# A change to a kernel

A Trainium2 kernel in Tile for eight cores. Each change is traced through the code before it is run; then its result is given, and at the end why.

## The inputs

From the reference program:

~~~python
D_MODEL = 1024
BATCH = 1
SEQ = 256
DEPTH = 2
N_MIXERS = 2
N_FOX = (DEPTH + 1) // 2
N_HGRN = DEPTH // 2
FOX_HEADS = 16
FOX_HEAD_DIM = D_MODEL // FOX_HEADS
FOX_BLOCK_Q = 128
HGRN_EXPAND = 128
HGRN_HEADS = D_MODEL // HGRN_EXPAND
HGRN_CHUNK = 64
D_FF = ((8 * D_MODEL // 3 + 127) // 128) * 128
N_SUB = 3
EPS = 1e-6
kernel_name = "fox_hgrn2_macaron_adaln_hybrid"
_drawn_inputs = setup_float32
def setup_float32(seed: int = 0) -> dict:
    key = jax.random.key(0)
    ks = jax.random.split(key, 16)
    D, F = D_MODEL, D_FF
    return {
        "x": _normal(ks[0], (BATCH, SEQ, D), 1.0),
        "c": _normal(ks[1], (BATCH, D), 1.0),
        "ada_w": _normal(ks[2], (DEPTH, D, N_SUB * 3 * D), D ** -0.5),
        "ada_b": _normal(ks[3], (DEPTH, N_SUB * 3 * D), 0.02),
        "norm_g": 1.0 + _normal(ks[4], (DEPTH, N_SUB, D), 0.02),
        "ffn_w_up": _normal(ks[5], (DEPTH, 2, D, 2 * F), D ** -0.5),
        "ffn_w_down": _normal(ks[6], (DEPTH, 2, F, D), F ** -0.5),
        "fox_w_in": _normal(ks[7], (N_FOX, D, 4 * D + FOX_HEADS), D ** -0.5),
        "fox_b_f": 2.0 + _normal(ks[8], (N_FOX, FOX_HEADS), 0.5),
        "fox_w_out": _normal(ks[9], (N_FOX, D, D), D ** -0.5),
        "hgrn_w_in": _normal(ks[10], (N_HGRN, D, 4 * D), D ** -0.5),
        "hgrn_norm_g": 1.0 + _normal(ks[11], (N_HGRN, D), 0.02),
        "hgrn_w_out": _normal(ks[12], (N_HGRN, D, D), D ** -0.5),
        "hgrn_lb_logits": _normal(ks[13], (DEPTH, D), 0.5),
        "final_norm_g": 1.0 + _normal(ks[14], (D,), 0.02),
    }
def setup_float32(seed=0):
    import zlib
    import numpy as np
    out = dict(_drawn_inputs(seed))
    spreads = {}
    factors = {}
    for name, (base, spread) in spreads.items():
        noise = np.random.default_rng([zlib.crc32(name.encode()), seed]).standard_normal(out[name].shape)
        drawn = base * np.exp(spread * noise) if base else spread * noise
        out[name] = __import__('jax').numpy.asarray(drawn.astype(out[name].dtype))
    for name, factor in factors.items():
        out[name] = (out[name] * factor).astype(out[name].dtype)
    return out
def setup_inputs():
    return {k: jnp.asarray(v).astype(jnp.bfloat16) for k, v in setup_float32(0).items()}
~~~

## The kernel

This version passes the check below. Parts that the changes do not touch are left out, as marked.

~~~python
import numpy as np
import ml_dtypes
from concourse import mybir, bass
from concourse.tile import TileContext
BF = mybir.dt.bfloat16
F32 = mybir.dt.float32
F32R = mybir.dt.float32r
AF = mybir.ActivationFunctionType
OP = mybir.AluOpType
AX = mybir.AxisListType
ALL8 = ("core_a", "core_b", "hbm")
EPS = 1e-6
FT = [128, 128, 96]
def input_shard_spec():
    return {
        "x": (None, None, ALL8),
        "c": (None, ALL8),
        "ada_w": (None, ALL8, None),
        "norm_g": (None, None, ALL8),
        "ffn_w_down": (None, None, ALL8, None),
        "fox_b_f": (None, ALL8),
        "fox_w_out": (None, ALL8, None),
# ... lines 23 to 27 left out
def _tables():
    bf = ml_dtypes.bfloat16
    i = np.arange(128)
    ident = np.eye(128, dtype=np.float32)
# ... lines 32 to 36 left out
    for l in range(7):
        B = 2 ** (l + 1)
# ... lines 39 to 53 left out
def kernel(tc: TileContext, ins: dict, outs: list) -> None:
# ... lines 55 to 57 left out
    ins = {k: v[tuple(slice(None) for _ in v.shape)] for k, v in ins.items()}
# ... lines 59 to 61 left out
    V, S, G, P, SP = nc.vector, nc.scalar, nc.gpsimd, nc.tensor, nc.sync
# ... lines 63 to 74 left out
    with pool_cm as sb, ps_cm as ps, man:
        def T(shape, dt, name, bufs=1, tag=None):
            return sb.tile(shape, dt, name=name, tag=tag or name, bufs=bufs)
        def PS(shape, tag, dt=F32):
            return ps.tile(shape, dt, name=tag, tag=tag, bufs={"up": 3, "y": 2, "sm": 3}[tag])
# ... lines 80 to 84 left out
        w_hq = T([128, 8, 2, 128], BF, "whq")
        w_hv = T([128, 8, 2, 128], BF, "whv")
        w_ho = T([128, 1024], BF, "who")
        tabA = T([128, 4, 128], BF, "tabA")
        tabB = T([128, 9, 128], F32R, "tabB")
        tabBb = T([128, 9, 128], BF, "tabBb")
        tabC = T([128, 8, 128], BF, "tabC")
        ident, tri, stri, cmask = (tabA[:, k, :] for k in range(4))
# ... lines 93 to 95 left out
        u_rc = [u_b[s % 2] for s in range(7)]
        a_rc = [a_b[s % 2] for s in range(6)]
        s_rc = [s_b[s % 2] for s in range(7)]
# ... lines 99 to 101 left out
        def load(dst, src, pace=0):
            i = SP.dma_start(out=dst, in_=src)
            if pace and len(last_dma) >= pace:
                tc.add_manual_dep(
                    i.ins,
                    last_dma[-pace].ins.name,
                    mybir.DependencyInfo(mybir.DependencyClass.Sync, mybir.DependencyReason.DATA),
                    reason="pace",
                )
            last_dma.append(i)
        def pslice(w):
            return bass.ds(pid * w, w)
        ada_t = {}
        def load_ada(s):
            t = T([128, 3072], BF, f"ada{s}", bufs=3, tag="ada")
            ada_t[s] = t
            l, sub = divmod(s, 3)
            for hf in range(4):
                load(
                    t[:, hf * 768 : (hf + 1) * 768],
                    ins["ada_w"][l, :, sub * 3072 + hf * 768 : sub * 3072 + (hf + 1) * 768],
                    pace=PACE[0],
                )
        def load_up(n):
            l, e = divmod(n, 2)
            src = ins["ffn_w_up"][l, e].rearrange("(k p) f -> p k f", p=128)
            for kk in range(4):
                for j in range(2):
                    load(
                        w_up[n][:, kk * 2 : kk * 2 + 2, j, :],
                        src[:, kk * 2 : kk * 2 + 2, bass.ds(pid * 352 + j * 2816, 352)],
                        pace=PACE[0],
                    )
        def load_dn(n):
            l, e = divmod(n, 2)
            for i in range(3):
                load(w_dn[n][: FT[i], i, :], ins["ffn_w_down"][l, e, i * 128 : i * 128 + FT[i], :], pace=PACE[0])
        def load_fox():
            src = ins["fox_w_in"][0].rearrange("(k p) f -> p k f", p=128)
            for dst, j in ((w_fq[:, :, 0, :], 0), (w_fq[:, :, 1, :], 1), (w_fv[:, :, 0:128], 2), (w_fq[:, :, 2, :], 3)):
                for kk in range(2):
                    r = slice(kk * 4, kk * 4 + 4)
                    load(dst[:, r, :], src[:, r, bass.ds(pid * 128 + j * 1024, 128)], pace=PACE[0])
            load(w_fv[:, :, 128:130], src[:, :, bass.ds(pid * 2 + 4096, 2)], pace=PACE[0])
            load(w_fo[:], ins["fox_w_out"][0], pace=PACE[0])
        def load_hgrn():
            src = ins["hgrn_w_in"][0].rearrange("(k p) f -> p k f", p=128)
            for dst, j in ((w_hq[:, :, 0, :], 0), (w_hv[:, :, 0, :], 1), (w_hv[:, :, 1, :], 2), (w_hq[:, :, 1, :], 3)):
                for kk in range(2):
                    r = slice(kk * 4, kk * 4 + 4)
                    load(dst[:, r, :], src[:, r, bass.ds(pid * 128 + j * 1024, 128)], pace=PACE[0])
            load(w_ho[:], ins["hgrn_w_out"][0], pace=PACE[0])
        PACE = [0]
# ... lines 155 to 160 left out
        S.dma_start(out=ccol[:], in_=ins["c"].rearrange("o p -> p o"))
        S.dma_start(out=xin[:], in_=ins["x"][0].rearrange("(h t) d -> t h d", h=2))
        S.dma_start(out=tabA[:].rearrange("p a b -> p (a b)"), in_=d_a[:, :])
        S.dma_start(out=rows[18:24, :], in_=ins["norm_g"].rearrange("l s d -> (l s) d"))
        S.dma_start(out=rows2[2:4, :], in_=ins["hgrn_lb_logits"])
        S.dma_start(out=rows2[0:1, :], in_=ins["final_norm_g"].rearrange("(o d) -> o d", o=1))
        S.dma_start(out=rows2[1:2, :], in_=ins["hgrn_norm_g"])
# ... lines 168 to 183 left out
        load_ada(4)
        load(tabC[:].rearrange("p a b -> p (a b)"), d_c[:, :], pace=PACE[0])
        load_hgrn()
        load_ada(5)
        load_up(3)
        load_dn(3)
        with tc.collective(replica_groups=[list(range(8))], shared_outs=shared, sems=48) as cc:
            sem_i = [0]
            def send(dst, src, acquire, **kw):
                sem = cc.sems[sem_i[0]]
                sem_i[0] += 1
                inc = cc.remote_dma_broadcast_einops(dst, src, remote_sem=sem, **kw)
                cc.wait_inc(sem, inc, acquire=[acquire])
            AG = "R p f -> S p R f"
            A2A = "R p S f -> S p R f"
            SSP = "R p f -> S (R p) f"
# ... lines 200 to 202 left out
            V.memset(ones128[:], 1.0 / 128)
            ones8 = T([8, 128], F32, "ones8")
            V.memset(ones8[:], 1.0 / 1024)
            onesr = T([128, 128], F32R, "onesr")
            V.memset(onesr[:].bitcast(F32), 1.0)
            mhalf = T([128, 1], F32, "mhalf")
            V.memset(mhalf[:], -0.5)
            epsc = T([128, 1], F32, "epsc")
            V.memset(epsc[:], EPS)
            xT = T([128, 2, 128], F32, "xT")
            cond = T([128, 1], BF, "cond")
            ce = T([128, 1], F32, "ce")
            S.activation(ce[:], ccol[:], AF.Exp, scale=-1.0)
            V.tensor_scalar(ce[:], ce[:], 1.0, None, OP.add)
            V.reciprocal(ce[:], ce[:])
            V.tensor_tensor(cond[:], ccol[:], ce[:], OP.mult)
            cols = T([128, 24], F32, "cols")
            cols2 = T([128, 4], F32, "cols2")
            px = PS([128, 2, 128], "up", BF)
            for h in range(2):
                P.transpose(px[:, h, :], xin[:, h, :], ident)
            V.tensor_copy(xT[:], px[:])
            gp = [T([128, 1], F32, f"gp{s}") for s in range(6)]
            gate = [T([128, 1], F32, f"gate{s}") for s in range(6)]
            shf = [T([128, 1], F32, f"shf{s}") for s in range(6)]
            def mods_mm(s):
                pm = PS([128, 24], "sm")
                for j in range(3):
                    for b in range(8):
                        k = j * 8 + b
                        P.matmul(
                            pm[:, k : k + 1], ada_t[s][:, k * 128 : (k + 1) * 128], cond[:], start=True, stop=True
                        )
                ms = T([128, 8, 3], F32, "msend", bufs=2)
                S.activation(ms[:].rearrange("p b j -> p j b"), pm[:].rearrange("p (j b) -> p j b", j=3), AF.Copy)
                send(m_rc[s][:], ms[:], m_rc[s][:], rearrange=A2A)
            def mods_fin(s):
                mod = T([128, 3], F32, "mod", bufs=2)
                V.tensor_reduce(mod[:], m_rc[s][:].rearrange("p r j -> p j r"), AX.X, OP.add)
                V.tensor_tensor(mod[:], mod[:], cols[:, s * 3 : s * 3 + 3], OP.add)
                V.tensor_scalar(gp[s][:], mod[:, 1:2], 1.0, cols[:, 18 + s : 19 + s], OP.add, OP.mult)
                V.tensor_scalar(gate[s][:], mod[:, 2:3], 1.0 if s in (1, 4) else 0.5, None, OP.mult)
                V.tensor_copy(shf[s][:], mod[:, 0:1])
            idf = T([128, 128], F32, "idf")
            G.tensor_copy(idf[:], ident)
            lb = T([128, 1], F32, "lb")
            oml = T([128, 1], F32, "oml")
            lnoml = T([128, 1], F32, "lnoml")
            lbrow = T([128, 128], F32, "lbrow")
            def lb_setup():
                pr = PS([128, 4], "sm", BF)
                P.transpose(pr[:], rows2[:], tabA[0:4, 0, 0:4])
                V.tensor_copy(cols2[:], pr[:])
                lbt = T([128, 4], F32, "lbt")
                V.tensor_tensor(lbt[:, 0:1], cols2[:, 2:3], cols2[:, 3:4], OP.max)
                V.tensor_scalar(lbt[:, 1:3], cols2[:, 2:4], lbt[:, 0:1], None, OP.subtract)
                S.activation(lbt[:, 1:3], lbt[:, 1:3], AF.Exp)
                V.tensor_tensor(lbt[:, 3:4], lbt[:, 1:2], lbt[:, 2:3], OP.add)
                V.reciprocal(lbt[:, 3:4], lbt[:, 3:4])
                V.tensor_tensor(lb[:], lbt[:, 2:3], lbt[:, 3:4], OP.mult)
                V.tensor_tensor(oml[:], lbt[:, 1:2], lbt[:, 3:4], OP.mult)
                S.activation(lnoml[:], oml[:], AF.Ln)
                lbB = T([128, 128], F32, "lbB")
                V.tensor_copy(lbB[:], lb[:].to_broadcast([128, 128]))
                return lbB
            def lb_setup2(lbB):
                plb = PS([128, 128], "sm")
                P.matmul(plb[:], lbB[:], idf[:], start=True, stop=True)
                V.tensor_copy(lbrow[:], plb[:])
            def norm_send(s, h):
                u = T([128, 129], BF, "u", bufs=4)
                if s < 6:
                    V.tensor_scalar(u[:, 0:128], xT[:, h, :], gp[s][:], None, OP.mult)
                    n = 128
                    if h == 0:
                        V.tensor_copy(u[:, 128:129], shf[s][:])
                        n = 129
                    send(u_rc[s][h][:, :, 0:n], u[:, 0:n], u_rc[s][h][:], repeat=AG)
                else:
                    V.tensor_scalar(u[:, 0:128], xT[:, h, :], cols2[:, 0:1], None, OP.mult)
                    pt = PS([128, 128], "sm", BF)
                    P.transpose(pt[:], u[:, 0:128], ident)
                    ut = T([128, 128], BF, "ut", bufs=2)
                    V.tensor_copy(ut[:], pt[:])
                    send(u_rc[s][h][:, :, 0:128], ut[:], u_rc[s][h][:], repeat=AG)
            def norm_sq(s, h):
                sq = T([128, 128], BF, "sq", bufs=4)
                S.activation(sq[:], xT[:, h, :], AF.Square)
                sqs[s, h] = sq
            sqs = {}
            def ss_send(s, h):
                sq = sqs[s, h]
                pq = PS([1, 128], "sm")
                P.matmul(pq[:], onesb[:, 0:1], sq[:], start=True, stop=True)
                ss = T([1, 128], F32, "ss", bufs=4)
                S.activation(ss[:], pq[:], AF.Copy)
                send(s_rc[s][h][:], ss[:], s_rc[s][h][:], repeat=SSP)
            def reduce_x(s, h):
                py = PS([128, 128], "sm")
                for r in range(8):
                    P.matmul(py[:], ident, a_rc[s][h][:, r, :], start=r == 0, stop=r == 7)
                V.scalar_tensor_tensor(xT[:, h, :], py[:], gate[s][:], xT[:, h, :], OP.mult, OP.add)
            def Ra(s, h):
                if s > 0:
                    reduce_x(s - 1, h)
                norm_send(s, h)
                norm_sq(s, h)
            def R(s, h):
                Ra(s, h)
                ss_send(s, h)
            def rstd_c(s, h):
                pm = PS([128, 1], "sm")
                P.matmul(pm[:], s_rc[s][h][:], ones8[:, 0:1], start=True, stop=True)
                r0 = T([128, 1], F32, "rstd0", bufs=2)
                V.tensor_scalar(r0[:], pm[:], EPS, None, OP.add)
                r = T([128, 1], F32, "rstdc", bufs=2)
                G.tensor_tensor(r[:], r0[:], mhalf[:], OP.pow)
                dg = T([128, 128], F32R, "rdiag", bufs=2)
                S.activation(dg[:], idf[:], AF.Copy, scale=r[:, 0:1])
                return r, dg
            def rstd_b(dg):
                pm = PS([128, 128], "sm")
                P.matmul(pm[:], onesr[:], dg[:], start=True, stop=True)
                r = T([128, 128], F32, "rstd", bufs=2)
                S.activation(r[:], pm[:], AF.Copy)
                return r
            bias_u = {}
            def U(s, h, n, hook, pre, post):
                hid = T([128, 3, 128], BF, "hid", bufs=2)
                N = 129 if h == 0 else 128
                urc = u_rc[s][h]
                pus = []
                def mm(i, j):
                    nf = FT[i]
                    if j == 0:
                        pus.append(PS([128, 2, 129], "up"))
                    for k in range(8):
                        P.matmul(
                            pus[i][:nf, j, 0:N],
                            w_up[n][:, k, j, i * 128 : i * 128 + nf],
                            urc[:, k, 0:N],
                            start=k == 0,
                            stop=k == 7,
                        )
# ... lines 347 to 361 left out
                def act2(i):
                    nf = FT[i]
                    t, sl = ts[i]
                    V.scalar_tensor_tensor(
                        hid[:nf, i, :], t[:nf, 1, :], bias_u[i][:nf, 1:2], sl[:nf], OP.add, OP.mult
                    )
# ... lines 368 to 409 left out
                return hid
            def D(s, h, parts, scale=None):
                ys = T([128, 8, 128], BF, "ys", bufs=2)
                py = [PS([128, 4, 128], "y") for _ in range(2)]
                for i, (w, a) in enumerate(parts):
                    for q in range(2):
                        for j in range(4):
                            c0 = (q * 4 + j) * 128
                            P.matmul(
                                py[q][:, j, :],
                                w[:, c0 : c0 + 128],
                                a,
                                start=i == 0 and j == 0,
                                stop=i == len(parts) - 1,
                                skip_group_check=True,
                            )
                if scale is not None:
                    sc = scale[:].unsqueeze(1).to_broadcast([128, 4, 128])
                    V.tensor_tensor(ys[:, 0:4, :], py[0][:], sc, OP.mult)
                    V.tensor_tensor(ys[:, 4:8, :], py[1][:], sc, OP.mult)
                else:
                    S.activation(ys[:, 0:4, :], py[0][:], AF.Copy)
                    V.tensor_copy(ys[:, 4:8, :], py[1][:])
                send(a_rc[s][h][:], ys[:], a_rc[s][h][:], rearrange=A2A)
            def ffn(s, h, n, hook, pre=None, post=None):
                hid = U(s, h, n, hook, pre, post)
                D(s, h, [(w_dn[n][: FT[i], i, :], hid[: FT[i], i, :]) for i in range(3)])
            def bias_tok(urc, w, width, extra=None):
                pb = PS([1, width], "sm")
                for k in range(8):
                    P.matmul(pb[:], urc[:, k, 128:129], w(k), start=k == 0, stop=k == 7 and extra is None)
                if extra is not None:
                    P.matmul(pb[:], onesb[0:1, 0:1], extra, start=False, stop=True)
                row = T([1, width], F32R, f"brow{width}")
                S.activation(row[:], pb[:], AF.Copy)
                return row
            def bias_tok2(row, width):
                pb = PS([128, width], "sm")
                P.matmul(pb[:], onesr[0:1, :], row[:], start=True, stop=True)
                bt = T([128, width], F32, f"btok{width}")
                S.activation(bt[:], pb[:], AF.Copy)
                return bt
            def feat(pf, i, urc, h, w):
                N = 129 if h == 0 else 128
                for k in range(8):
                    P.matmul(pf[:, i, 0:N], w(k), urc[:, k, 0:N], start=k == 0, stop=k == 7)
            def sigm(o, z):
                S.activation(o, z, AF.Exp, scale=-1.0)
                S.activation(o, o, AF.Ln, bias=1.0)
                S.activation(o, o, AF.Exp, scale=-1.0)
            fx = {}
            def fox1(s, h, hook):
                urc = u_rc[s][h]
                if h == 0:
# ... lines 464 to 504 left out
                if h == 0:
                    S.activation(b3[:, 2:3], pf[:, 2, 128:129], AF.Copy)
                vt = T([128, 128], BF, f"fv{h}")
                V.scalar_tensor_tensor(vt[:], pt[:, 0:128], rc[:], bt[:, 0:128], OP.mult, OP.add)
                fx["v", h] = vt
                V.tensor_tensor(t3[:, 2], pf[:, 2, 0:128], rb[:], OP.mult)
                fx["k", h] = 128 * (h + 1)
                sg = T([128, 128], F32, "fsg", bufs=2)
                fx["a", h] = t3, qT, sg
            def fox2(s, h):
                K = fx["k", h]
                t3, qT, sg = fx["a", h]
                b3, kT = fx["b3"], fx["kT"]
                sc = [PS([128, 256], "up") for _ in range(2)]
                for hd in range(2):
                    r0 = hd * 64
                    P.matmul(
                        sc[hd][:, 0:K], qT[r0 : r0 + 64, :], kT[r0 : r0 + 64, 0:K], start=True, stop=False,
                        skip_group_check=True,
                    )
                mx = T([128, 2], F32, "fmx", bufs=2)
                for hd in range(2):
                    P.matmul(sc[hd][:, K - 128 : K], ident, cmask, start=False, stop=False, skip_group_check=True)
                    for b in range(h + 1):
                        for m in range(2):
                            P.matmul(
                                sc[hd][:, b * 128 : b * 128 + 128],
                                fx["z", b][:, m, hd : hd + 1].to_broadcast([128, 128]),
                                tri if b == h else stri,
                                start=False,
                                stop=m == 1,
                                skip_group_check=True,
                            )
                    V.tensor_reduce(mx[:, hd : hd + 1], sc[hd][:, 0:K], AX.X, OP.max)
                V.tensor_scalar(mx[:], mx[:], -0.125, None, OP.mult)
                pr = T([128, 2, 256], BF, "fp", bufs=2)
                rs = T([128, 2], F32, "frs", bufs=2)
                for hd in range(2):
                    S.activation(
                        pr[:, hd, 0:K], sc[hd][:, 0:K], AF.Exp, bias=mx[:, hd : hd + 1], scale=0.125,
                        accum_out=rs[:, hd : hd + 1],
                    )
                fx["e", h] = pr, rs
            def fox2b(s, h):
                K = fx["k", h]
                pr, rs = fx["e", h]
                t3, qT, sg = fx["a", h]
                b3 = fx["b3"]
                V.reciprocal(rs[:], rs[:])
                pn = T([128, 2, 256], BF, "fpn", bufs=2)
                for hd in range(2):
                    V.tensor_scalar(pn[:, hd, 0:K], pr[:, hd, 0:K], rs[:, hd : hd + 1], None, OP.mult)
                zg = T([128, 128], F32, "fzg", bufs=2)
                V.tensor_scalar(zg[:], t3[:, 2, :], b3[:, 2:3], -40.0, OP.add, OP.max)
                sigm(sg[:], zg[:])
                fx["p", h] = pn, sg
            def fox3a(s, h):
                K = fx["k", h]
                pn, sg = fx["p", h]
                pT = T([128, 2, 2, 128], BF, "fpT", bufs=2)
                for hd in range(2):
                    pp = PS([128, 2, 128], "sm", BF)
                    for b in range(h + 1):
                        P.transpose(pp[:, b, :], pn[:, hd, b * 128 : b * 128 + 128], ident)
                    (S.copy if hd else V.tensor_copy)(pT[:, hd, 0 : h + 1, :], pp[:, 0 : h + 1, :])
                fx["pT", h] = pT
            def fox3b(s, h):
                pT = fx["pT", h]
                pn, sg = fx["p", h]
                po = PS([128, 128], "up")
                for hd in range(2):
                    r0 = hd * 64
                    for b in range(h + 1):
                        P.matmul(
                            po[r0 : r0 + 64, :], fx["v", b][:, r0 : r0 + 64], pT[:, hd, b, :], start=b == 0, stop=b == h,
                            skip_group_check=True,
                        )
                og = T([128, 128], BF, "fog", bufs=2)
                V.tensor_tensor(og[:], po[:], sg[:], OP.mult)
                fx["og", h] = og
            def fox3c(s, h):
                D(s, h, [(w_fo[:], fx["og", h][:])])
            hg = {}
            def hg1p(s, h, hook):
                urc = u_rc[s][h]
                wv = lambda k: w_hv[:, k].rearrange("p a b -> p (a b)")
                if h == 0:
                    S.preload_act_table_set("natural_log_exp_and_others")
                rc, dg = rstd_c(s, h)
                if h == 0:
                    row = bias_tok(urc, wv, 256)
                pz = PS([128, 256], "up")
                for k in range(8):
                    P.matmul(pz[:], urc[:, k, 0:128], wv(k), start=k == 0, stop=k == 7)
                pf = PS([128, 3, 129], "up")
                if h == 0:
                    hg["bt"] = bias_tok2(row, 256)
                feat(pf, 0, urc, h, lambda k: w_hq[:, k, 0, :])
                if hook:
                    hook[0]()
                rb = rstd_b(dg)
                feat(pf, 1, urc, h, lambda k: w_hv[:, k, 0, :])
                if hook:
                    hook[1]()
                feat(pf, 2, urc, h, lambda k: w_hq[:, k, 1, :])
                hg["p", h] = pz, pf, rc, rb
            def hg1e(s, h):
                pz, pf, rc, rb = hg["p", h]
                zt = T([128, 256], F32, "hzt", bufs=2)
                V.scalar_tensor_tensor(zt[:], pz[:], rc[:], hg["bt"][:], OP.mult, OP.add)
                e = T([128, 256], F32, "he", bufs=2)
                V.tensor_scalar(e[:], zt[:], -40.0, None, OP.max)
                S.activation(e[:], e[:], AF.Exp, scale=-1.0)
                f = T([128, 128], F32, "hf", bufs=2)
                V.tensor_tensor(f[:], e[:, 0:128], lbrow[:], OP.mult)
                S.activation(e[:], e[:], AF.Ln, bias=1.0)
                S.activation(f[:], f[:], AF.Ln, bias=1.0)
                L = T([128, 128], F32R, "hL", bufs=2)
                V.tensor_tensor(L[:], f[:], e[:, 0:128], OP.subtract)
                S.activation(e[:, 128:256], e[:, 128:256], AF.Exp, scale=-1.0)
                vt = T([128, 128], BF, f"hv{h}")
                V.tensor_tensor(vt[:], zt[:, 128:256], e[:, 128:256], OP.mult)
                hg["v", h] = vt
                if h == 0:
                    b3 = T([128, 3], F32, "hb3")
                    S.activation(b3[:], pf[:, :, 128], AF.Copy)
                    hg["b3"] = b3
                b3 = hg["b3"]
                t3 = T([128, 3, 128], F32, "t3", bufs=2)
                V.tensor_tensor(t3[:], pf[:, :, 0:128], rb[:].unsqueeze(1).to_broadcast([128, 3, 128]), OP.mult)
                qT = T([128, 128], BF, "hqT", bufs=2)
                kT = T([128, 128], BF, "hkT", bufs=2)
                ek = T([128, 128], F32, "hek", bufs=2)
                V.tensor_scalar(ek[:], t3[:, 1, :], b3[:, 1:2], 40.0, OP.add, OP.min)
                S.activation(ek[:], ek[:], AF.Exp)
                S.activation(ek[:], ek[:], AF.Ln, bias=1.0)
                S.activation(kT[:], ek[:], AF.Exp, bias=lnoml[:, 0:1], scale=-1.0)
                S.activation(qT[:], t3[:, 0, :], AF.Identity, bias=b3[:, 0:1])
                zg = T([128, 128], F32, "hzg", bufs=2)
                eg = T([128, 128], F32, "heg", bufs=2)
                V.tensor_scalar(zg[:], t3[:, 2, :], b3[:, 2:3], None, OP.add)
                V.tensor_scalar(eg[:], zg[:], -40.0, None, OP.max)
                hg["a", h] = L, kT, qT, zg, eg
            def hg2(s, h):
                L, kT, qT, zg, eg = hg["a", h]
                E = T([128, 8, 128], BF, "hE", bufs=2)
                for q in range(2):
                    pe = PS([128, 4, 128], "y")
                    if q == 0 or h == 0:
                        P.matmul(
                            pe[:].rearrange("p a b -> p (a b)"),
                            L[:],
                            tabB[:, q * 4 : q * 4 + 4, :].rearrange("p a b -> p (a b)"),
                            start=True,
                            stop=True,
                        )
                    else:
                        P.matmul(
                            pe[:, 0:3].rearrange("p a b -> p (a b)"),
                            L[:],
                            tabB[:, 4:7, :].rearrange("p a b -> p (a b)"),
                            start=True,
                            stop=True,
                        )
                        P.matmul(pe[:, 3], L[:], tabB[:, 8, :], start=True, stop=True)
                    S.activation(E[:, q * 4 : q * 4 + 4, :], pe[:], AF.Exp)
                EK = T([128, 8, 128], BF, "hEK", bufs=2)
                EQ = T([128, 8, 128], BF, "hEQ", bufs=2)
                kb = kT[:].unsqueeze(1)
                qb = qT[:].unsqueeze(1)
                nk, nq = (4, 3) if h == 0 else (3, 4)
                V.tensor_tensor(EK[:, 0:4], E[:, 0:4], kb.to_broadcast([128, 4, 128]), OP.mult)
                V.tensor_tensor(EQ[:, 0:4], E[:, 0:4], qb.to_broadcast([128, 4, 128]), OP.mult)
                V.tensor_tensor(EK[:, 4 : 4 + nk], E[:, 4 : 4 + nk], kb.to_broadcast([128, nk, 128]), OP.mult)
                V.tensor_tensor(EQ[:, 4 : 4 + nq], E[:, 4 : 4 + nq], qb.to_broadcast([128, nq, 128]), OP.mult)
                hg["e", h] = EK, EQ
            def hg3(s, h):
                L, kT, qT, zg, eg = hg["a", h]
                EK, EQ = hg["e", h]
                Am = T([128, 8, 128], BF, "hAm", bufs=2)
                for q in range(2):
                    pa = PS([128, 4, 128], "up")
                    for i in range(4):
                        l = q * 4 + i
                        lk, rq = (EK[:, l, :], EQ[:, l, :]) if l < 7 else (kT[:], qT[:])
                        P.matmul(pa[:, i, :], lk, rq, start=True, stop=True)
                    V.tensor_tensor(Am[:, q * 4 : q * 4 + 4], pa[:], tabC[:, q * 4 : q * 4 + 4, :], OP.mult)
                if h == 0:
                    hg["KC"] = EK
                else:
                    pc = PS([128, 128], "sm")
                    P.matmul(pc[:], hg["KC"][:, 7, :], EQ[:, 7, :], start=True, stop=True)
                    Ac = T([128, 128], BF, "hAc")
                    S.activation(Ac[:], pc[:], AF.Copy)
                    hg["Ac"] = Ac
                hg["m", h] = Am
                sigm(eg[:], eg[:])
                V.scalar_tensor_tensor(eg[:], zg[:], cols2[:, 1:2], eg[:], OP.mult, OP.mult)
            def hg4(s, h, hook):
                eg = hg["a", h][4]
                Am = hg["m", h]
                vt = hg["v", h]
                po = PS([128, 128], "sm")
                for l in range(8):
                    P.matmul(po[:], vt[:], Am[:, l, :], start=l == 0, stop=l == 7 and h == 0)
                if h == 1:
                    P.matmul(po[:], hg["v", 0][:], hg["Ac"][:], start=False, stop=True)
                og = T([128, 128], BF, "hog", bufs=2)
                V.tensor_tensor(og[:], po[:], eg[:], OP.mult)
                osq = T([128, 128], BF, "hosq", bufs=2)
                S.activation(osq[:], po[:], AF.Square)
                if hook:
                    hook[0]()
                pn = PS([128, 128], "sm")
                P.matmul(pn[:], ones128[:], osq[:], start=True, stop=True)
                rs = T([128, 128], F32, "hrs", bufs=2)
                S.activation(rs[:], pn[:], AF.Ln, bias=epsc[:, 0:1])
                S.activation(rs[:], rs[:], AF.Exp, scale=-0.5)
                D(s, h, [(w_ho[:], og[:])], rs)
                if hook:
                    hook[1]()
            def final(h):
                rc, _ = rstd_c(6, h)
                o = T([128, 8, 128], BF, "ofin", bufs=2)
                V.tensor_scalar(o[:], u_rc[6][h][:, :, 0:128], rc[:], None, OP.mult)
                SP.dma_start(out=out[0, h * 128 : h * 128 + 128, :], in_=o[:].rearrange("p a b -> p (a b)"))
            norm_sq(0, 0)
            norm_sq(0, 1)
            ss_send(0, 0)
            ss_send(0, 1)
            mods_mm(0)
            lb_setup2(lb_setup())
            S.preload_act_table_set("silu_and_others")
            pr = PS([128, 24], "sm", BF)
            P.transpose(pr[:], rows[:], tabA[0:24, 0, 0:24])
            V.tensor_copy(cols[:], pr[:])
            mods_fin(0)
            norm_send(0, 0)
            norm_send(0, 1)
            def hooks(s, h):
                return (lambda: Ra(s, h), lambda: ss_send(s, h))
            def run_ffn(s, n):
                ffn(s, 0, n, hooks(s, 1) if s else None, post=(lambda: mods_mm(s + 1)) if s < 5 else None)
                if s == 2:
                    for q in range(3):
                        S.activation(tabB[:, q * 3 : q * 3 + 3], tabBb[:, q * 3 : q * 3 + 3], AF.Copy)
                ffn(s, 1, n, hooks(s + 1, 0), pre=(lambda: mods_fin(s + 1)) if s < 5 else None)
            def run_fox(s):
                hk = hooks(s, 1)
                nx = hooks(s + 1, 0)
                fox1(s, 0, hk + (lambda: None,))
                fox2(s, 0)
                mods_mm(s + 1)
                fox2b(s, 0)
                fox1(s, 1, [lambda: fox3a(s, 0), lambda: fox3b(s, 0), lambda: fox3c(s, 0)])
                mods_fin(s + 1)
                fox2(s, 1)
                nx[0]()
                fox2b(s, 1)
                nx[1]()
                fox3a(s, 1)
                fox3b(s, 1)
                fox3c(s, 1)
            def run_hgrn(s):
                hg1p(s, 0, hooks(s, 1))
                hg1e(s, 0)
                mods_mm(s + 1)
                hg1p(s, 1, None)
                hg2(s, 0)
                hg1e(s, 1)
                hg3(s, 0)
                hg2(s, 1)
                hg4(s, 0, None)
                hg3(s, 1)
                mods_fin(s + 1)
                hg4(s, 1, hooks(s + 1, 0))
            run_ffn(0, 0)
            run_fox(1)
            run_ffn(2, 1)
            run_ffn(3, 2)
            run_hgrn(4)
            run_ffn(5, 3)
            R(6, 1)
            final(0)
            final(1)
~~~

## The check

Each version is built for the chip and then run in the instruction-level simulator with its race detector on. The run must end, and the outputs must be finite and agree with the reference within bounds. A version can fail by a data race, a semaphore race, a deadlock, NaN or inf, wrong values, a read of memory that it has not written, or a refusal by the build. The simulator fills memory that was never written with NaN and refuses most reads of bytes that still belong to an earlier tile. Tile gives a tile its slot at its first write; tiles of one tag take their slots in the order in which the code first writes them, while other ready work may be reordered; a deadlock over slots is found when the kernel is built.

## Change 1, to the kernel above

~~~diff
--- before.py
+++ after.py
@@ -249,10 +249,11 @@
             oml = T([128, 1], F32, "oml")
             lnoml = T([128, 1], F32, "lnoml")
             lbrow = T([128, 128], F32, "lbrow")
-            def lb_setup():
+            def lb_setup0():
                 pr = PS([128, 4], "sm", BF)
                 P.transpose(pr[:], rows2[:], tabA[0:4, 0, 0:4])
                 V.tensor_copy(cols2[:], pr[:])
+            def lb_setup():
                 lbt = T([128, 4], F32, "lbt")
                 V.tensor_tensor(lbt[:, 0:1], cols2[:, 2:3], cols2[:, 3:4], OP.max)
                 V.tensor_scalar(lbt[:, 1:3], cols2[:, 2:4], lbt[:, 0:1], None, OP.subtract)
@@ -585,9 +586,10 @@
             def fox3c(s, h):
                 D(s, h, [(w_fo[:], fx["og", h][:])])
             hg = {}
-            def hg1p(s, h, hook):
+            def wv(k):
+                return w_hv[:, k].rearrange("p a b -> p (a b)")
+            def hg_tok(s, h):
                 urc = u_rc[s][h]
-                wv = lambda k: w_hv[:, k].rearrange("p a b -> p (a b)")
                 if h == 0:
                     S.preload_act_table_set("natural_log_exp_and_others")
                 rc, dg = rstd_c(s, h)
@@ -596,151 +598,179 @@
                 pz = PS([128, 256], "up")
                 for k in range(8):
                     P.matmul(pz[:], urc[:, k, 0:128], wv(k), start=k == 0, stop=k == 7)
-                pf = PS([128, 3, 129], "up")
                 if h == 0:
                     hg["bt"] = bias_tok2(row, 256)
+                hg["pz", h] = pz, rc, dg
+            def hg_feat(s, h, hook):
+                urc = u_rc[s][h]
+                pf = PS([128, 2, 129], "up")
                 feat(pf, 0, urc, h, lambda k: w_hq[:, k, 0, :])
                 if hook:
                     hook[0]()
-                rb = rstd_b(dg)
-                feat(pf, 1, urc, h, lambda k: w_hv[:, k, 0, :])
+                hg["rb", h] = rstd_b(hg["pz", h][2])
+                feat(pf, 1, urc, h, lambda k: w_hq[:, k, 1, :])
                 if hook:
                     hook[1]()
-                feat(pf, 2, urc, h, lambda k: w_hq[:, k, 1, :])
-                hg["p", h] = pz, pf, rc, rb
-            def hg1e(s, h):
-                pz, pf, rc, rb = hg["p", h]
-                zt = T([128, 256], F32, "hzt", bufs=2)
-                V.scalar_tensor_tensor(zt[:], pz[:], rc[:], hg["bt"][:], OP.mult, OP.add)
-                e = T([128, 256], F32, "he", bufs=2)
-                V.tensor_scalar(e[:], zt[:], -40.0, None, OP.max)
-                S.activation(e[:], e[:], AF.Exp, scale=-1.0)
+                hg["pf", h] = pf
+            def hg_a1(h):
+                pz, rc, _ = hg["pz", h]
+                zc = T([128, 128], F32, "hzc", bufs=2)
+                V.scalar_tensor_tensor(zc[:], pz[:, 0:128], rc[:], hg["bt"][:, 0:128], OP.mult, OP.add)
+                V.tensor_scalar(zc[:], zc[:], -40.0, None, OP.max)
+                e = T([128, 128], F32, "he", bufs=2)
+                S.activation(e[:], zc[:], AF.Exp, scale=-1.0)
+                hg["a1", h] = zc, e
+            def hg_a2(h):
+                zc, e = hg["a1", h]
                 f = T([128, 128], F32, "hf", bufs=2)
-                V.tensor_tensor(f[:], e[:, 0:128], lbrow[:], OP.mult)
+                V.tensor_tensor(f[:], e[:], lbrow[:], OP.mult)
                 S.activation(e[:], e[:], AF.Ln, bias=1.0)
                 S.activation(f[:], f[:], AF.Ln, bias=1.0)
+                V.tensor_tensor(zc[:], zc[:], e[:], OP.add)
                 L = T([128, 128], F32R, "hL", bufs=2)
-                V.tensor_tensor(L[:], f[:], e[:, 0:128], OP.subtract)
-                S.activation(e[:, 128:256], e[:, 128:256], AF.Exp, scale=-1.0)
-                vt = T([128, 128], BF, f"hv{h}")
-                V.tensor_tensor(vt[:], zt[:, 128:256], e[:, 128:256], OP.mult)
-                hg["v", h] = vt
-                if h == 0:
-                    b3 = T([128, 3], F32, "hb3")
-                    S.activation(b3[:], pf[:, :, 128], AF.Copy)
-                    hg["b3"] = b3
-                b3 = hg["b3"]
-                t3 = T([128, 3, 128], F32, "t3", bufs=2)
-                V.tensor_tensor(t3[:], pf[:, :, 0:128], rb[:].unsqueeze(1).to_broadcast([128, 3, 128]), OP.mult)
-                qT = T([128, 128], BF, "hqT", bufs=2)
-                kT = T([128, 128], BF, "hkT", bufs=2)
-                ek = T([128, 128], F32, "hek", bufs=2)
-                V.tensor_scalar(ek[:], t3[:, 1, :], b3[:, 1:2], 40.0, OP.add, OP.min)
-                S.activation(ek[:], ek[:], AF.Exp)
-                S.activation(ek[:], ek[:], AF.Ln, bias=1.0)
-                S.activation(kT[:], ek[:], AF.Exp, bias=lnoml[:, 0:1], scale=-1.0)
-                S.activation(qT[:], t3[:, 0, :], AF.Identity, bias=b3[:, 0:1])
-                zg = T([128, 128], F32, "hzg", bufs=2)
-                eg = T([128, 128], F32, "heg", bufs=2)
-                V.tensor_scalar(zg[:], t3[:, 2, :], b3[:, 2:3], None, OP.add)
-                V.tensor_scalar(eg[:], zg[:], -40.0, None, OP.max)
-                hg["a", h] = L, kT, qT, zg, eg
-            def hg2(s, h):
-                L, kT, qT, zg, eg = hg["a", h]
-                E = T([128, 8, 128], BF, "hE", bufs=2)
+                V.tensor_tensor(L[:], f[:], e[:], OP.subtract)
+                kt = T([128, 128], BF, "hkt", bufs=2)
+                S.activation(kt[:], zc[:], AF.Exp, scale=-1.0)
+                hg["a2", h] = L, kt
+            def hg_b1(h):
+                L, kt = hg["a2", h]
+                pes = [PS([128, 4, 128], "y") for _ in range(2)]
+                pk = PS([128, 128], "sm", BF)
+                P.transpose(pk[:], kt[:], ident)
                 for q in range(2):
-                    pe = PS([128, 4, 128], "y")
+                    o = pes[q][:].rearrange("p a b -> p (a b)")
                     if q == 0 or h == 0:
                         P.matmul(
-                            pe[:].rearrange("p a b -> p (a b)"),
-                            L[:],
-                            tabB[:, q * 4 : q * 4 + 4, :].rearrange("p a b -> p (a b)"),
-                            start=True,
-                            stop=True,
+                            o, L[:], tabB[:, q * 4 : q * 4 + 4, :].rearrange("p a b -> p (a b)"), start=True, stop=True
                         )
                     else:
                         P.matmul(
-                            pe[:, 0:3].rearrange("p a b -> p (a b)"),
-                            L[:],
-                            tabB[:, 4:7, :].rearrange("p a b -> p (a b)"),
-                            start=True,
-                            stop=True,
+                            o[:, 0:384], L[:], tabB[:, 4:7, :].rearrange("p a b -> p (a b)"), start=True, stop=True
                         )
-                        P.matmul(pe[:, 3], L[:], tabB[:, 8, :], start=True, stop=True)
-                    S.activation(E[:, q * 4 : q * 4 + 4, :], pe[:], AF.Exp)
-                EK = T([128, 8, 128], BF, "hEK", bufs=2)
-                EQ = T([128, 8, 128], BF, "hEQ", bufs=2)
-                kb = kT[:].unsqueeze(1)
-                qb = qT[:].unsqueeze(1)
-                nk, nq = (4, 3) if h == 0 else (3, 4)
-                V.tensor_tensor(EK[:, 0:4], E[:, 0:4], kb.to_broadcast([128, 4, 128]), OP.mult)
-                V.tensor_tensor(EQ[:, 0:4], E[:, 0:4], qb.to_broadcast([128, 4, 128]), OP.mult)
-                V.tensor_tensor(EK[:, 4 : 4 + nk], E[:, 4 : 4 + nk], kb.to_broadcast([128, nk, 128]), OP.mult)
-                V.tensor_tensor(EQ[:, 4 : 4 + nq], E[:, 4 : 4 + nq], qb.to_broadcast([128, nq, 128]), OP.mult)
-                hg["e", h] = EK, EQ
-            def hg3(s, h):
-                L, kT, qT, zg, eg = hg["a", h]
+                        P.matmul(o[:, 384:512], L[:], tabB[:, 8, :], start=True, stop=True)
+                hg["b1", h] = pes, pk
+            def hg_b2(h):
+                pes, pk = hg["b1", h]
+                kT = T([128, 128], BF, "hkT", bufs=2)
+                S.activation(kT[:], pk[:], AF.Copy, scale=oml[:, 0:1])
+                E = T([128, 8, 128], BF, "hE", bufs=2)
+                for q in range(2):
+                    S.activation(E[:, q * 4 : q * 4 + 4, :], pes[q][:], AF.Exp)
+                hg["b2", h] = kT, E
+            def hg_c(h):
+                pf, rb = hg["pf", h], hg["rb", h]
+                if h == 0:
+                    b3 = T([128, 2], F32, "hb3")
+                    V.tensor_copy(b3[:], pf[:, :, 128])
+                    hg["b3"] = b3
+                b3 = hg["b3"]
+                t2 = T([128, 2, 128], F32, "ht2", bufs=2)
+                V.tensor_tensor(t2[:], pf[:, :, 0:128], rb[:].unsqueeze(1).to_broadcast([128, 2, 128]), OP.mult)
+                qT = T([128, 128], BF, "hqT", bufs=2)
+                V.tensor_scalar(qT[:], t2[:, 0, :], b3[:, 0:1], None, OP.add)
+                hg["q", h] = qT, t2
+            def hg_e(h, q):
+                kT, E = hg["b2", h]
+                qT, t2 = hg["q", h]
+                if q == 0:
+                    hg["e", h] = T([128, 8, 128], BF, "hEK", bufs=2), T([128, 8, 128], BF, "hEQ", bufs=2)
                 EK, EQ = hg["e", h]
-                Am = T([128, 8, 128], BF, "hAm", bufs=2)
-                for q in range(2):
-                    pa = PS([128, 4, 128], "up")
-                    for i in range(4):
-                        l = q * 4 + i
-                        lk, rq = (EK[:, l, :], EQ[:, l, :]) if l < 7 else (kT[:], qT[:])
-                        P.matmul(pa[:, i, :], lk, rq, start=True, stop=True)
-                    V.tensor_tensor(Am[:, q * 4 : q * 4 + 4], pa[:], tabC[:, q * 4 : q * 4 + 4, :], OP.mult)
-                if h == 0:
-                    hg["KC"] = EK
-                else:
-                    pc = PS([128, 128], "sm")
-                    P.matmul(pc[:], hg["KC"][:, 7, :], EQ[:, 7, :], start=True, stop=True)
-                    Ac = T([128, 128], BF, "hAc")
-                    S.activation(Ac[:], pc[:], AF.Copy)
-                    hg["Ac"] = Ac
-                hg["m", h] = Am
+                nk, nq = (4, 4) if q == 0 else ((4, 3) if h == 0 else (3, 4))
+                a, b = q * 4, q * 4
+                V.tensor_tensor(
+                    EK[:, a : a + nk], E[:, a : a + nk], kT[:].unsqueeze(1).to_broadcast([128, nk, 128]), OP.mult
+                )
+                V.tensor_tensor(
+                    EQ[:, b : b + nq], E[:, b : b + nq], qT[:].unsqueeze(1).to_broadcast([128, nq, 128]), OP.mult
+                )
+            def hg_f1(h, q):
+                EK, EQ = hg["e", h]
+                kT, qT = hg["b2", h][0], hg["q", h][0]
+                pa = PS([128, 4, 128], "up")
+                for i in range(4):
+                    l = q * 4 + i
+                    lk, rq = (EK[:, l, :], EQ[:, l, :]) if l < 7 else (kT[:], qT[:])
+                    P.matmul(pa[:, i, :], lk, rq, start=True, stop=True)
+                if q == 0:
+                    hg["m", h] = T([128, 8, 128], BF, "hAm", bufs=2)
+                V.tensor_tensor(hg["m", h][:, q * 4 : q * 4 + 4], pa[:], tabC[:, q * 4 : q * 4 + 4, :], OP.mult)
+            def hg_f2():
+                pc = PS([128, 128], "sm")
+                P.matmul(pc[:], hg["e", 0][0][:, 7, :], hg["e", 1][1][:, 7, :], start=True, stop=True)
+                Ac = T([128, 128], BF, "hAc")
+                S.activation(Ac[:], pc[:], AF.Copy)
+                hg["Ac"] = Ac
+            def hg_v(h):
+                pz, rc, _ = hg["pz", h]
+                zv = T([128, 128], F32, "hzv", bufs=2)
+                V.scalar_tensor_tensor(zv[:], pz[:, 128:256], rc[:], hg["bt"][:, 128:256], OP.mult, OP.add)
+                ev = T([128, 128], F32, "hev", bufs=2)
+                V.tensor_scalar(ev[:], zv[:], -40.0, None, OP.max)
+                sigm(ev[:], ev[:])
+                vt = T([128, 128], BF, f"hv{h}")
+                V.tensor_tensor(vt[:], zv[:], ev[:], OP.mult)
+                hg["v", h] = vt
+            def hg_g(h):
+                t2, b3 = hg["q", h][1], hg["b3"]
+                eg = T([128, 128], F32, "heg", bufs=2)
+                V.tensor_scalar(eg[:], t2[:, 1, :], b3[:, 1:2], -40.0, OP.add, OP.max)
                 sigm(eg[:], eg[:])
-                V.scalar_tensor_tensor(eg[:], zg[:], cols2[:, 1:2], eg[:], OP.mult, OP.mult)
-            def hg4(s, h, hook):
-                eg = hg["a", h][4]
-                Am = hg["m", h]
-                vt = hg["v", h]
+                zg = T([128, 128], F32, "hzg", bufs=2)
+                V.tensor_scalar(zg[:], t2[:, 1, :], b3[:, 1:2], cols2[:, 1:2], OP.add, OP.mult)
+                V.tensor_tensor(eg[:], zg[:], eg[:], OP.mult)
+                hg["g", h] = eg
+            def hg_o1(h):
+                Am, vt, eg = hg["m", h], hg["v", h], hg["g", h]
                 po = PS([128, 128], "sm")
+                if h == 1:
+                    P.matmul(po[:], hg["v", 0][:], hg["Ac"][:], start=True, stop=False)
                 for l in range(8):
-                    P.matmul(po[:], vt[:], Am[:, l, :], start=l == 0, stop=l == 7 and h == 0)
-                if h == 1:
-                    P.matmul(po[:], hg["v", 0][:], hg["Ac"][:], start=False, stop=True)
-                og = T([128, 128], BF, "hog", bufs=2)
-                V.tensor_tensor(og[:], po[:], eg[:], OP.mult)
+                    P.matmul(po[:], vt[:], Am[:, l, :], start=l == 0 and h == 0, stop=l == 7)
                 osq = T([128, 128], BF, "hosq", bufs=2)
                 S.activation(osq[:], po[:], AF.Square)
-                if hook:
-                    hook[0]()
+                og = T([128, 128], F32, "hog0", bufs=2)
+                V.tensor_tensor(og[:], po[:], eg[:], OP.mult)
+                hg["o", h] = osq, og
+            def hg_o2(s, h):
+                osq, og0 = hg["o", h]
                 pn = PS([128, 128], "sm")
                 P.matmul(pn[:], ones128[:], osq[:], start=True, stop=True)
                 rs = T([128, 128], F32, "hrs", bufs=2)
                 S.activation(rs[:], pn[:], AF.Ln, bias=epsc[:, 0:1])
                 S.activation(rs[:], rs[:], AF.Exp, scale=-0.5)
-                D(s, h, [(w_ho[:], og[:])], rs)
-                if hook:
-                    hook[1]()
+                og = T([128, 128], BF, "hog", bufs=2)
+                V.tensor_tensor(og[:], og0[:], rs[:], OP.mult)
+                hg["og", h] = og
+            def hg_o3(s, h):
+                D(s, h, [(w_ho[:], hg["og", h][:])])
             def final(h):
-                rc, _ = rstd_c(6, h)
+                pm = PS([128, 1], "sm")
+                P.matmul(pm[:], s_rc[6][h][:], ones8[:, 0:1], start=True, stop=True)
+                rc = T([128, 1], F32, "rstdf", bufs=2)
+                S.activation(rc[:], pm[:], AF.Ln, bias=epsc[:, 0:1])
+                S.activation(rc[:], rc[:], AF.Exp, scale=-0.5)
                 o = T([128, 8, 128], BF, "ofin", bufs=2)
-                V.tensor_scalar(o[:], u_rc[6][h][:, :, 0:128], rc[:], None, OP.mult)
-                SP.dma_start(out=out[0, h * 128 : h * 128 + 128, :], in_=o[:].rearrange("p a b -> p (a b)"))
+                V.tensor_scalar(o[:, 0:4], u_rc[6][h][:, 0:4, 0:128], rc[:], None, OP.mult)
+                S.activation(o[:, 4:8], u_rc[6][h][:, 4:8, 0:128], AF.Copy, scale=rc[:, 0:1])
+                for q in range(2):
+                    (SP if q == 0 else S).dma_start(
+                        out=out[0, h * 128 : h * 128 + 128, q * 512 : q * 512 + 512],
+                        in_=o[:, q * 4 : q * 4 + 4].rearrange("p a b -> p (a b)"),
+                    )
             norm_sq(0, 0)
             norm_sq(0, 1)
             ss_send(0, 0)
             ss_send(0, 1)
             mods_mm(0)
-            lb_setup2(lb_setup())
-            S.preload_act_table_set("silu_and_others")
+            lb_setup0()
             pr = PS([128, 24], "sm", BF)
             P.transpose(pr[:], rows[:], tabA[0:24, 0, 0:24])
             V.tensor_copy(cols[:], pr[:])
             mods_fin(0)
             norm_send(0, 0)
             norm_send(0, 1)
+            lbB = lb_setup()
+            S.preload_act_table_set("silu_and_others")
             def hooks(s, h):
                 return (lambda: Ra(s, h), lambda: ss_send(s, h))
             def run_ffn(s, n):
@@ -766,24 +796,53 @@
                 fox3b(s, 1)
                 fox3c(s, 1)
             def run_hgrn(s):
-                hg1p(s, 0, hooks(s, 1))
-                hg1e(s, 0)
+                nx = hooks(s + 1, 0)
+                hg_tok(s, 0)
+                hg_feat(s, 0, hooks(s, 1))
+                hg_a1(0)
+                hg_a2(0)
+                hg_b1(0)
+                hg_c(0)
+                hg_b2(0)
+                hg_tok(s, 1)
+                hg_feat(s, 1, None)
+                hg_e(0, 0)
+                hg_a1(1)
+                hg_e(0, 1)
+                hg_f1(0, 0)
+                hg_a2(1)
+                hg_f1(0, 1)
+                hg_v(0)
+                hg_b1(1)
                 mods_mm(s + 1)
-                hg1p(s, 1, None)
-                hg2(s, 0)
-                hg1e(s, 1)
-                hg3(s, 0)
-                hg2(s, 1)
-                hg4(s, 0, None)
-                hg3(s, 1)
+                hg_c(1)
+                hg_b2(1)
+                hg_g(0)
+                hg_e(1, 0)
+                hg_o1(0)
+                hg_e(1, 1)
+                hg_o2(s, 0)
+                hg_f1(1, 0)
+                hg_o3(s, 0)
+                hg_f1(1, 1)
+                hg_f2()
+                hg_v(1)
+                hg_g(1)
                 mods_fin(s + 1)
-                hg4(s, 1, hooks(s + 1, 0))
-            run_ffn(0, 0)
+                hg_o1(1)
+                nx[0]()
+                hg_o2(s, 1)
+                nx[1]()
+                hg_o3(s, 1)
+            ffn(0, 0, 0, None, post=lambda: mods_mm(1))
+            lb_setup2(lbB)
+            ffn(0, 1, 0, hooks(1, 0), pre=lambda: mods_fin(1))
             run_fox(1)
             run_ffn(2, 1)
             run_ffn(3, 2)
             run_hgrn(4)
             run_ffn(5, 3)
+            S.preload_act_table_set("natural_log_exp_and_others")
             R(6, 1)
             final(0)
             final(1)
~~~

### Trace

1. The diff, hunk by hunk.
 - `lb_setup` splits. `lb_setup0` (one "sm" bank) writes `cols2`; the rest keeps `lbt`, `lb`, `oml`, `lnoml`, `lbB`.
 - `hg1p` becomes `hg_tok` ("up" tile `pz`, "sm" tiles) and `hg_feat` ("up" tile `pf` [128,2,129]). `wv` moves to kernel scope.
 - `hg1e` to `hg4` become `hg_a1`…`hg_o3`. New tags: hzc, hkt, ht2, hzv, hev, hog0. `he` is halved; hzt and hek are gone. A PE transpose `pk` ("sm", BF) now makes k.
 - `final` computes rstd with Ln/Exp and splits the scaling and the store over two engines.
 - The prologue places `lb_setup()` after `norm_send(0, 1)`, and `lb_setup2(lbB)` between the halves of ffn 0.
 - `run_hgrn` is reordered; `run_ffn(0, 0)` is written out; one table preload is added.

2. Prologue. `cols2` is written by `V.tensor_copy(cols2[:], pr[:])` in `lb_setup0`, before `lb_setup` reads columns 2 and 3 and long before hgrn reads column 1 and `norm_send(6, h)` column 0. `lbrow` is written by `V.tensor_copy(lbrow[:], plb[:])` during ffn 0; its only reader is `hg_a2`. `oml` is written in `lb_setup` and read in `hg_b2`. `lnoml` loses its reader, which leaves nothing unwritten being read. The written-out ffn 0 calls match `run_ffn(0, 0)`: hook None for s=0, `post` mods_mm(1), then hooks(1,0) with `pre` mods_fin(1). The `s == 2` branch does not apply.

3. Is k still the same function? Formerly kT = exp(lnoml − ln(1+e^z)) = oml·sigmoid(−z), from `w_hv[:, k, 0, :]` feature-major. Now zc = max(z,−40) and e = exp(−zc). `hg_a2` reads e into f, then replaces it with ln(1+e^−z), then `V.tensor_tensor(zc[:], zc[:], e[:], OP.add)` gives z + ln(1+e^−z) = ln(1+e^z). `kt` = exp of its negative = sigmoid(−z), token-major. At z=−40 the sum cancels to about 0 with fp32 error of some 1e−6, so kt≈1. At large positive z, e is tiny and kt underflows toward 0. No infinity arises, since e is at most e^40.

4. The transpose: `P.transpose(pk[:], kt[:], ident)` has bf16 input, bf16 output, 128 unit-step columns. The Trainium skill's PSUM page says a 2-byte transpose writes pairs as words, correct for even, 4-byte aligned runs; 128 is even and the tile starts a bank. `hg_b2` applies `scale=oml[:, 0:1]` per partition; after the transpose the partition is the feature, which is what `oml` is indexed by. The bf16 PSUM read by ScalarE is legal.

5. Features: `pf` slots 0 and 1 hold `w_hq[:, k, 0, :]` and `w_hq[:, k, 1, :]`, the old slots 0 and 2. Slot 1's `start=True` clears written-bits only after slot 0's eight-matmul group has ended, so no partial sum is lost. `b3` [128,2] copies `pf[:, :, 128]` at h=0, where N=129 wrote columns 128 and 257. q uses b3 column 0 and the gate column 1. `hg_g` gives (t+b)·norm_g·sigmoid, the old product. Each VectorE instruction here has at most one PSUM tensor input.

6. Do the "up" slots (3) deadlock? First writes: pz0, pf0, pz1, pf1, pa(0,0), pa(0,1), pa(1,0), pa(1,1). pz0, pf0, pz1 fill the slots. pf1 needs pf0 released: its readers are the b3 copy and `t2`, both in `hg_c(0)`, traced earlier and needing only `rb`. At pa(0,0) the live tiles are pz0 (last read in `hg_v(0)`), pz1 (`hg_v(1)`) and pf1 (`hg_c(1)`). Both `hg_v(0)` and `hg_c(1)` are written after `hg_f1(0, 0)`. So in strict code order pa(0,0) would stall for ever.

7. Can pa(0,0) obtain a bank out of code order? The pz0 release needs only `V.scalar_tensor_tensor(zv[:], pz[:, 128:256], rc[:], ...)`: rc0 and `bt` exist already, and "hzv" has two free slots. Nothing in it depends on a pa tile. The pf1 release needs the `t2` multiply of `hg_c(1)`, which depends on rb1 and pf1 alone. Both are VectorE work that is ready while the Am multiply is not, and ready work may be reordered. pa(0,0) takes the first freed bank, pa(0,1) the other freed bank or pa(0,0)'s own after Am. pa(1,0) and pa(1,1) then cycle, with pz1 released by `hg_v(1)`, which needs no pa tile either. The cycle does not form.

8. "y" (2): `hg_b1(0)` takes both, freed by the two Exp of `hg_b2(0)`. `hg_b1(1)` takes both, freed by `hg_b2(1)`, whose inputs are pk, pes and oml. `hg_o3(0)` then takes both. "sm" (3): pk is held only until the kT copy. mods_mm, po, pn, pc and py each drain through their own following reader; none waits on a later "sm" tile. SBUF tags: EK of h=0 must live until `hg_f2`; with bufs=2 it shares only with h=1. rc0 lives until `hg_v(0)`; "rstdc" has two slots and `final` uses "rstdf". The halves of E, EK and EQ read are all written: h=0 has EK 4:8 and EQ 4:7, h=1 EK 4:7 and EQ 4:8; `hg_f2` reads EK0 plane 7 and EQ1 plane 7, and `hg_f1` at l=7 uses kT and qT.

9. Output accumulation: for h=1, `P.matmul(po[:], hg["v", 0][:], hg["Ac"][:], start=True, stop=False)` opens and l=0..7 add with start False; for h=0, l=0 opens. `Ac` comes from `hg_f2`, before `hg_o1(1)`. In `hg_b1` at h=1, q=1 two start=True matmuls share a bank on disjoint columns, each a complete group; clearing bits leaves data intact. Scaling og by rs before `D` equals scaling ys after, because rs has identical rows and varies per token column.

10. Remote buffers and semaphores. Sends: 6 mods + 14 norm + 14 ss + 12 D = 46, under 48, each with its own semaphore index in one trace order shared by all cores. Reads of u_rc[4][h] and s_rc[4][h] (pz, bias, pf, rstd) all feed og and hence the D(4,h) send, so no peer can send step 6 data over them first. `mods_fin(5)` precedes `nx[0]`, so gp[5] is ready; `reduce_x(4, 0)` follows `hg_o3(0)` on every core, so no core waits for an unsent block.

11. `final`: `pm` is [8,128]ᵀ·[8,1], as in `rstd_c`; Ln with bias `epsc`, then Exp at −0.5, is the same rstd. `o[:, 0:4]` and `o[:, 4:8]` are disjoint, each stored to its own 512 columns. The ACT queue already issues DMAs. Ln and Exp share the preloaded table set by the Trainium skill's ScalarE page; the preload itself changes no values.

12. Space: tags shrink by 5,120 B and grow by 7,680 B plus the small rstdf tiles, per partition. The total cannot be formed from the visible lines, and the growth is small. `_tables`, `act1` and `fox1` are partly left out; nothing changed rests on their content beyond tables already used the same way.

13. Forecast: values, written bytes, semaphores and remote reuse all close. The riskiest point is pa(0,0), written in code before the reads that free its bank. It closes on `V.scalar_tensor_tensor(zv[:], pz[:, 128:256], ...)`, ready work independent of any pa tile. A pass is expected, with a slot deadlock as the residual risk.

Verdict before the run: it passes the check (chance of passing: 86 in 100).

### Result

The version deadlocked.

~~~text
concourse.bass_interp.DeadlockException: Deadlock detected!
Tile up_1788 (needed by I-1789, InstMatmult from kernel.py::693) is waiting for a slot of tag 'up' (without tag= or offset=, a tile's tag is its name) of pool 'ps' (bufs=3); all of that tag's slots are held by up_1652, up_1747, up_1756.
If the tiles on a line above must be live at the same time, raise bufs= for their tag or give some of them another tag.
Core 0, ins I-1790, InstMatmult from kernel.py::693 deadlocked waiting for instruction I-1789, InstMatmult from kernel.py::693 to start in instruction I-1790
Core 0, ins I-1791, InstMatmult from kernel.py::693 deadlocked waiting for instruction I-1790, InstMatmult from kernel.py::693 to start in instruction I-1791
Core 0, ins I-1794, InstTensorTensor from kernel.py::696 deadlocked waiting for instruction I-1789, InstMatmult from kernel.py::693 to complete in instruction I-1794
Core 0, ins I-1794, InstTensorTensor from kernel.py::696 deadlocked waiting for instruction I-1791, InstMatmult from kernel.py::693 to complete in instruction I-1794
Core 0, ins I-1794, InstTensorTensor from kernel.py::696 deadlocked waiting for instruction I-1792, Inst
~~~

## Trying a fix

Step 6 found it: up_1788, needed by I-1789 at line 693, is pa(0,0); holders up_1652, up_1747 and up_1756 are pz0, pz1 and pf1. Step 7's escape by reordering did not happen. The repair must put `hg_v(0)` before `hg_f1(0, 0)`.

~~~diff
--- before.py
+++ after.py
@@ -810,8 +810,8 @@
                 hg_a1(1)
                 hg_e(0, 1)
+                hg_v(0)
                 hg_f1(0, 0)
                 hg_a2(1)
                 hg_f1(0, 1)
-                hg_v(0)
                 hg_b1(1)
                 mods_mm(s + 1)
~~~

`hg_v(0)` reads only pz0, rc0 and `bt`, so it frees one of the three "up" slots before pa(0,0). Each later pa tile can reuse the slot that the previous Am multiply frees, even in code order with pz1 and pf1 still held. The "y" and "sm" tags also close in code order, and no tile is added. The remaining risk is a second fault, such as wrong values, that the deadlock hid. Chance of passing: 88 in 100.

The patched version passed the check.

The run confirms that moving `hg_v(0)` ahead of `hg_f1(0, 0)` cures the fault for the check and that no second fault was hidden; the patched version was not run on a chip. "The repair must put" is too strong: moving only the `zv` read, or `hg_c(1)`, also frees a slot. The patch gives up the written place of the whole `hg_v(0)` behind both score blocks.

## Why change 1 failed

The rule is a count: the first write of a tile is safe without reordering when fewer than `bufs` earlier tiles of its tag still have their last use in that same instruction or written later. It comes from the slots that a tag shares, with no promised reordering to free one. Before the change, `hg1e(0)` and `hg1e(1)` read all of `pz` and `pf` before `hg3(0)`.

On a chip. The build stops while the instructions are being ordered, so no program exists and nothing reaches a chip.

The trace in hindsight. Step 6 had the fault: "in strict code order pa(0,0) would stall for ever." Step 7 then took a permission, "ready work may be reordered", as a promise that the scheduler would lift the releasing reads over the blocked multiply. No printed line guarantees that, and neither the printed code nor the message shows why the scheduler did not do it.

Its conclusion "The cycle does not form" falls with that assumption, and so does step 13's statement that the point "closes on" the `zv` read. The list of last readers in step 6 should have decided the verdict.

Step 12's two totals are each 1,024 bytes too high, though the net growth that they give, 2,560 bytes per partition, is right. Removing `hzt` and `hek` and halving `he` saves 4,096; the new two-buffer tags `hzc`, `hkt`, `ht2`, `hzv`, `hev` and `hog0` take 6,656, before padding and `rstdf`. Space was not the failure: the patched version keeps all these tags and passed.

To carry over. When a change moves a first write or a last use of a tile, in PSUM or SBUF, count for each first write of its tag the earlier tiles whose last use is written later; if they fill `bufs`, do not count on permitted reordering to free one.
